# A change to a kernel

A Trainium2 kernel in Tile. Each change is traced through the code before it is run; then its result is given, and at the end why.

## The inputs

From the reference program:

~~~python
D_MODEL = 2048
BATCH = 1
SEQ = 256
DEPTH = 1
DEC_BATCH = 8
DEC_SEQ = 4
PAST_LEN = 256
PAGE_SIZE = 128
D_RNN = D_MODEL // 2
RNN_BLOCKS = 8
RNN_BLK = D_RNN // RNN_BLOCKS
RNN_CONV = 4
LRU_C = 8.0
HEAD_DIM = 128
D_ATT = D_MODEL // 2
N_HEADS = D_ATT // HEAD_DIM
N_KV = 2
HPG = N_HEADS // N_KV
KV_W = 2 * N_KV * HEAD_DIM
CMP_BLOCK = 32
CMP_STRIDE = 16
SLC_BLOCK = 64
TOPK = 8
WINDOW = 512
WIN_Q_BLOCK = 128
D_FF = 3 * D_MODEL
FFN_CONV = 3
D_IN = 2 * D_RNN + D_ATT + 3 * KV_W + 3 * N_HEADS + 2 * D_MODEL
RMS_EPS = 1e-6
NEG = -1e30
FORCE = 1e9
kernel_name = 'hawk_nsa_convffn_step'
~~~

The reference program's inputs, by name, type and shape:

~~~text
x_prompt: float32 [1, 256, 2048]
x_sample: float32 [8, 4, 2048]
cache_kv_cmp: float32 [1, 20, 128, 2, 2, 128]
cache_kv_slc: float32 [1, 20, 128, 2, 2, 128]
cache_kv_win: float32 [1, 8, 256, 2, 2, 128]
state_rnn_h: float32 [1, 8, 1024]
state_rnn_conv: float32 [1, 8, 3, 1024]
state_ffn_conv: float32 [1, 8, 2, 6144]
page_table: int32 [8, 2]
norm_mix: float32 [1, 2048]
w_in: float32 [1, 2048, 8728]
rnn_conv_w: float32 [1, 4, 1024]
rnn_conv_b: float32 [1, 1024]
rnn_wa: float32 [1, 8, 128, 128]
rnn_ba: float32 [1, 1024]
rnn_wx: float32 [1, 8, 128, 128]
rnn_bx: float32 [1, 1024]
rnn_lambda: float32 [1, 1024]
cmp_w: float32 [1, 2, 32, 128, 128]
cmp_pos: float32 [1, 2, 32, 128]
w_proj_rnn: float32 [1, 1024, 2048]
w_proj_att: float32 [1, 1024, 2048]
w_out: float32 [1, 2048, 2048]
norm_ffn: float32 [1, 2048]
ffn_w_gate: float32 [1, 2048, 6144]
ffn_w_up: float32 [1, 2048, 6144]
ffn_conv_w: float32 [1, 3, 6144]
ffn_conv_b: float32 [1, 6144]
ffn_w_down: float32 [1, 6144, 2048]
norm_final: float32 [2048]
~~~

## The kernel

This version passes the check below. Parts that the changes do not touch are left out, as marked.

~~~python
import math
from contextlib import ExitStack
import numpy as np
import concourse.bass as bass
import concourse.tile as tile
from concourse import mybir
from concourse._compat import with_exitstack
F32 = mybir.dt.float32
F32R = mybir.dt.float32r
BF16 = mybir.dt.bfloat16
I32 = mybir.dt.int32
AF = mybir.ActivationFunctionType
ALU = mybir.AluOpType
AX = mybir.AxisListType
PSUM = bass.MemoryType.PSUM
P = 128
D = 2048
NP = 256
NB = 8
TS = 4
NS = NB * TS
N = NP + NS
KD = D // P
DR = 1024
RB = DR // P
NH = 8
NG = 2
HPG = NH // NG
DFF = 6144
FB = DFF // P
NPOOL = 20
EPS = 1e-6
BIG = 1e30
SC = 1.0 / math.sqrt(P)
RW = 3 + NP + NB * (3 + TS)
RC = RW - 3
FW = 2 + NP + NB * (2 + TS)
FC = FW - 2
RS = 320
SLOPE = [2.0 ** -(h + 1) for h in range(NH)]
V_GM, V_GF, V_GL = 0, 16, 32
V_CW, V_CB, V_BA, V_BX, V_LAM = 48, 80, 88, 96, 104
V_FW, V_FB = 112, 256
V_N = 304
C_ID, C_NDP, C_NDC, C_CM, C_SL = 0, 128, 512, 544, 576
C_NDS, C_NDSC, C_SLR, C_REP, C_MP, C_RM = 584, 872, 1000, 1002, 1130, 1134
C_N = 1142
def constants():
# ... lines 49 to 51 left out
    for o, t0, n in ((0, 0, 128), (128, 128, 256)):
        d = (t[:, None] + t0) - np.arange(n)[None, :]
        c[:, C_NDP + o:C_NDP + o + n] = np.where(d >= 0, -d, -BIG)
    for tb in range(2):
        n = np.arange(16)
        d = (t[:, None] + tb * 128) - (16 * n + 31)[None, :]
        ok = (d >= 0) & (n < 15)[None, :]
        c[:, C_NDC + 16 * tb:C_NDC + 16 * tb + 16] = np.where(ok, -d, -BIG)
        c[:, C_CM + 16 * tb:C_CM + 16 * tb + 16] = ok
    c[:, C_SL:C_SL + 8] = np.array(SLOPE)[None, :]
    b, p, s = t // 16, (t // 4) % 4, t % 4
    c[:, C_NDS:C_NDS + 256] = -(256 + s[:, None] - np.arange(256)[None, :])
    kb, ks = np.arange(NS) // TS, np.arange(NS) % TS
    ok = (b[:, None] == kb[None, :]) & (ks[None, :] <= s[:, None])
    c[:, C_NDS + 256:C_NDS + 288] = np.where(ok, -(s[:, None] - ks[None, :]), -BIG)
    kb, kn = t // 16, t % 16
    ok = (b[:, None] == kb[None, :]) & (kn < 15)[None, :]
    c[:, C_NDSC:C_NDSC + 128] = np.where(ok, -(256 + s[:, None] - (16 * kn + 31)[None, :]), -BIG)
    for g in range(NG):
        c[:, C_SLR + g] = np.array(SLOPE)[g * HPG + p]
# ... lines 72 to 76 left out
def body(ctx, tc, a, o):
    nc = tc.nc
    V, S, G, T = nc.vector, nc.scalar, nc.gpsimd, nc.tensor
    ctx.enter_context(tc.manual_schedule())
    cst = ctx.enter_context(tc.tile_pool(name="cst", bufs=1))
    wt = ctx.enter_context(tc.tile_pool(name="wt", bufs=3))
    hp = ctx.enter_context(tc.tile_pool(name="hp", bufs=1))
    tmp = ctx.enter_context(tc.tile_pool(name="tmp", bufs=2))
    ps = ctx.enter_context(tc.tile_pool(name="ps", bufs=2, space=PSUM))
    def bank(tag, bufs):
        return lambda: ps.tile([P, 512], F32, tag=tag, name="ps_" + tag, bufs=bufs)
    psg, pss, pst, pso, psb = bank("g", 2), bank("s", 2), bank("t", 1), bank("o", 1), bank("b", 2)
    def pool(name, side="left", bufs=1):
        cm = tc.tile_pool(name=name, bufs=bufs, side=side, reuse_waits="tile")
        return cm, cm.__enter__()
    def close(cm):
        cm.__exit__(None, None, None)
    def w_tiles(src, shape=(8, P)):
        raw = wt.tile([P, *shape], F32, tag="raw", name="raw", bufs=4)
        if src is not None:
            nc.sync.dma_start(raw, src)
        return raw
    def w_parts(raw):
        shape = list(raw.shape)
        wh = wt.tile(shape, F32R, tag="wh", name="wh", bufs=3)
        wl = wt.tile(shape, F32R, tag="wl", name="wl", bufs=3)
        return wh, wl
# ... lines 104 to 107 left out
    GN = len(srcs) - 1
# ... lines 109 to 118 left out
    def load_w():
        i = at_[0]
        at_[0] += 1
        while len(ready) < min(i + 3, len(srcs)):
# ... lines 123 to 126 left out
            if n == GN:
                w = wt.tile([P, KD, 64], F32R, tag="wh", name="wg2", bufs=3)
                V.memset(w[:, :, 24:32].bitcast(F32), 0.0)
                ready.append((w[:, :, 0:24], w[:, :, 32:56], w))
            else:
                ready.append(w_parts(raws[n]))
            split(*ready[n][:2], raws[n])
        return ready[i]
    def split(hi, lo, src, eng=V):
        S.activation(hi, src, AF.Copy)
        eng.tensor_sub(lo, src, hi.bitcast(F32))
    def split3(part, src):
        rest = ap.tile([P, 512], F32, tag="rest", name="rest", bufs=2)
        shape = part(0).shape
        r = rest[:, :int(np.prod(shape[1:]))]
        if len(shape) == 3:
            r = r.rearrange("p (a b) -> p a b", b=shape[2])
        elif len(shape) == 4:
            r = r.rearrange("p (a b c) -> p a b c", b=shape[2], c=shape[3])
        S.activation(part(0), src, AF.Copy)
        yield r
        S.activation(part(1), r, AF.Copy)
        V.tensor_sub(part(2), r, part(1))
    def mm3(out, wh, wl, xh, xl, first, last):
        T.matmul(out, wh, xh, start=first, stop=False)
        T.matmul(out, wh, xl, start=False, stop=False)
        T.matmul(out, wl, xh, start=False, stop=last)
    def unit(out, n, xh, xl):
        for i in range(n):
            wh, wl = load_w()
            for k in range(8):
                kk = 8 * i + k
                mm3(out, wh[:, k], wl[:, k], xh[:, kk], xl[:, kk], kk == 0, kk == 8 * n - 1)
            if i < n - 1:
                yield
    late = []
    def run(gens, side=None):
        n = 0
        for g in gens:
            old, late[:] = late[:], []
            for _ in g:
                for f in old:
                    f()
                old, late[:] = late[:], []
                for f in (side or {}).get(n, ()):
                    f()
                n += 1
            late[:] = old + late
    vec = cst.tile([P, V_N], F32, name="vec")
    cs = cst.tile([P, C_N], F32, name="cs")
    ones = cst.tile([P, P], F32, name="ones")
    V.memset(ones, 1.0)
    mhalf = cst.tile([P, 4], F32, name="mhalf")
    V.memset(mhalf, -0.5)
    warm = tmp.tile([P, 4], F32, tag="rt", name="warm", bufs=1)
    ident = cs[:, C_ID:C_ID + P]
    def vcol(c, j):
        return vec[:, c + j:c + j + 1]
    def rows(pool, k, name, off, tag=None):
        t = pool.tile([P, k, RS], F32R, tag=tag or name, name=name)
        return t[:, :, off:off + N]
    hh = rows(hp, KD, "hh", 0)
    gap = hp.tile([P, 48], F32, tag="gap", name="gap")
    hl = rows(hp, KD, "hl", 8)
    def norm_in(x, gcol, hi, lo):
        S.activation(hi, x, AF.Copy, scale=gcol)
        V.scalar_tensor_tensor(lo, x, gcol, hi.bitcast(F32), op0=ALU.mult, op1=ALU.subtract)
    def squares(acc, x, first):
        if first:
            G.tensor_mul(acc[:, :N], x, x)
        else:
            sq = tmp.tile([P, N], F32, tag="sx", name="sq", bufs=2)
            G.tensor_mul(sq, x, x)
            G.tensor_add(acc[:, :N], acc[:, :N], sq)
    def new_acc():
        acc = tmp.tile([P, 384], F32, tag="cv", name="acc")
        V.memset(acc[:, N:], 0.0)
        return acc
    def rms_sum(q, acc, first, last):
        for tb in range(3):
            T.matmul(q[:, tb:tb + 1], acc[:, tb * P:(tb + 1) * P], ones[:, 0:1], start=first and tb == 0, stop=last,
                     skip_group_check=True)
    def rms_root(q):
        ms = tmp.tile([P, 4], F32, tag="ms", name="ms", bufs=1)
        V.tensor_scalar(ms[:, :3], q[:, :3], 1.0 / D, EPS, op0=ALU.mult, op1=ALU.add)
        rt = tmp.tile([P, 4], F32, tag="rt", name="rt", bufs=1)
        G.tensor_tensor(rt[:, :3], ms[:, :3], mhalf[:, :3], op=ALU.pow)
        return rt
    def rms_bcast(rt):
        q = pss()
        for tb in range(3):
            n = min(P, N - tb * P)
            T.matmul(q[:, tb * P:tb * P + n], rt[:, tb:tb + 1].to_broadcast([P, P]), ident[:, :n], start=True, stop=True)
        return q
    def rms_rows(q):
        rb = tmp.tile([P, N], F32, tag="rb", name="rb", bufs=1)
        S.activation(rb, q[:, :N], AF.Copy)
        return rb
    def wake(q, n):
        for _ in range(n):
            T.matmul(q[:, :P], ones, ones, start=True, stop=True)
    zcm, zp = pool("zp")
    q_sb = zp.tile([P, NH, N], F32, name="q_sb")
    xcm, xp = pool("xp", side="right")
    acc = new_acc()
    acc2 = q_sb[:, 0:2]
# ... lines 233 to 235 left out
    def x_load(c):
        xc = xp.tile([P, 2, N], F32, tag="xc", name="xc", bufs=3)
        raw = w_tiles(None)
        for k0, k1 in ((0, 1), (1, 2)) if c < 2 else ((0, 2),):
            nc.sync.dma_start(xc[:, k0:k1], a["x"][:, 2 * c + k0:2 * c + k1])
            (nc.sync if c + k0 else nc.scalar).dma_start(raw[:, 4 * k0:4 * k1], a["wkc"][c][:, 4 * k0:4 * k1])
        if c == 5:
            nc.sync.dma_start(vec[:, KD:], a["vec"][:, KD:])
            nc.sync.dma_start(cs, a["cst"])
        return xc, raw
    def x_squares(c, xc):
        i = 0 if c == 0 else 2 + 2 * (c % 2)
        sq = q_sb[:, i:i + 2]
        S.activation(sq, xc, AF.Square)
        return sq
    prev = None
    for c in range(8):
        xc, raw = x_load(c)
        if c == 0:
            S.activation(warm, mhalf, AF.Copy)
        wh, wl = w_parts(raw)
        for k2 in range(2):
            k = 2 * c + k2
            if c == 0:
                w4 = slice(4 * k2, 4 * k2 + 4)
                V.tensor_copy(wh[:, w4], raw[:, w4])
                norm_in(xc[:, k2], vcol(V_GM, k), hh[:, k], hl[:, k])
                V.tensor_sub(wl[:, w4], raw[:, w4], wh[:, w4].bitcast(F32))
                continue
            norm_in(xc[:, k2], vcol(V_GM, k), hh[:, k], hl[:, k])
            if c == 1:
                w4 = slice(4 * k2, 4 * k2 + 4)
                split(wh[:, w4], wl[:, w4], raw[:, w4])
            elif k2 == 0:
                split(wh, wl, raw)
        if prev is not None and c > 1:
            V.tensor_add(acc2, acc2, prev)
        prev = x_squares(c, xc)
        for k2 in range(2):
            k = 2 * c + k2
            if c == 0:
                for n, (w, x) in enumerate(((wh, hh), (wh, hl), (wl, hh))):
                    for j in range(4):
                        T.matmul(kz[j][:, :N], w[:, 4 * k2 + j], x[:, k], start=k == 0 and n == 0, stop=False)
            else:
                for j in range(4):
                    mm3(kz[j][:, :N], wh[:, 4 * k2 + j], wl[:, 4 * k2 + j], hh[:, k], hl[:, k], False, k == KD - 1)
    close(xcm)
    ycm, yp = pool("yp")
    kcm, kp = pool("kp", side="right")
    kv = [(yp if i else kp).tile([P, 4, N], F32, name=f"kv{i}") for i in range(3)]
    gt = yp.tile([56, N], F32, name="gt")
    kc = [yp.tile([P, NG, 9, 16], F32, name=f"kc{c}") for c in range(2)]
    yh = yp.tile([P, RB, N], F32R, name="yh")
    yl = yp.tile([P, RB, N], F32R, name="yl")
    rcm, rp = pool("rp", side="right")
    xr = rp.tile([P, RB, RW], F32, name="xr")
    gr = rp.tile([P, RB, N], F32, name="gr")
    st = rp.tile([P, RB, NB, 3], F32, name="st")
    h0 = rp.tile([P, RB, NB], F32, name="h0")
    A = rp.tile([P, RB, RW], F32, name="A")
    B = rp.tile([P, RB, RW], F32, name="B")
    C = rp.tile([P, RB, RW], F32, name="C")
    orn = rp.tile([P, RB, 36], F32, name="orn")
    nc.sync.dma_start(st, a["rcs"])
    nc.sync.dma_start(h0, a["rh0"])
    rb = None
    def samp(t):
        return t[:, :, 3 + NP:].rearrange("p k (b t) -> p k b t", t=3 + TS)
    def ptok(t):
        return t.rearrange("p (b t) -> p b t", t=TS)
# ... lines 307 to 310 left out
    def xr_out(j, q):
        V.tensor_mul(xr[:, j, 3:3 + NP], q[:, :NP], rb[:, :NP])
        V.tensor_mul(xs[:, j, :, 3:], ptok(q[:, NP:N]), ptok(rb[:, NP:]))
    qx = [psg(), psg()]
    lam = vec[:, V_LAM:V_LAM + 8]
    lt = [rp.tile([P, 8], F32, name=f"lt{i}") for i in range(6)]
    sp4 = rp.tile([P, 8], F32, name="sp4")
    mone = rp.tile([P, 1], F32, name="mone")
    V.memset(mone, -1.0)
    def r_lam0():
        V.tensor_scalar(lt[0], lam, -1.0, None, op0=ALU.mult)
        V.tensor_tensor(lt[1], lam, lt[0], op=ALU.min)
        S.activation(lt[2], lt[1], AF.Exp)
    def r_lam1():
        V.tensor_scalar(lt[3], lt[2], 2.0, None, op0=ALU.add)
        V.reciprocal(lt[3], lt[3])
        V.tensor_mul(lt[3], lt[3], lt[2])
        V.tensor_mul(lt[4], lt[3], lt[3])
        V.tensor_scalar(lt[5], lt[4], 1.0 / 19.0, None, op0=ALU.mult)
        for n in (17, 15, 13, 11, 9, 7, 5, 3):
            V.scalar_tensor_tensor(lt[5], lt[5], 1.0 / n, lt[4], op0=ALU.add, op1=ALU.mult)
        V.scalar_tensor_tensor(lt[5], lt[5], 1.0, lt[3], op0=ALU.add, op1=ALU.mult)
        V.tensor_scalar(lt[0], lt[0], 0.0, 4.0, op0=ALU.max, op1=ALU.mult)
        V.scalar_tensor_tensor(sp4, lt[5], 8.0, lt[0], op0=ALU.mult, op1=ALU.add)
# ... lines 335 to 355 left out
    pt_i = cst.tile([1, 2 * NB], I32, name="pt_i")
    nc.sync.dma_start(pt_i, a["pt"])
    pages = []
    def page(i):
        return bass.ds(pages[i], 1)
    def unit_xr(j):
        q = psg()
        yield from unit(q[:, :N], 2, hh, hl)
        xr_out(j, q)
        yield
    def unit_gr(j):
        q = psg()
        yield from unit(q[:, :N], 2, hh, hl)
        V.tensor_mul(gr[:, j], q[:, :N], rb)
        yield
    def unit_q(j):
        q = psg()
        yield from unit(q[:, :N], 2, hh, hl)
        V.scalar_tensor_tensor(q_sb[:, j], q[:, :N], SC / SLOPE[j], rb, op0=ALU.mult, op1=ALU.mult)
        yield
    def unit_kv(br, j):
        q = psg()
        yield from unit(q[:, :N], 2, hh, hl)
        V.tensor_mul(kv[br][:, j], q[:, :N], rb)
        if j == 3:
            nc.gpsimd.dma_start(o[f"kv{br}"], kv[br])
        yield
    cvs = {}
    def r_conv0(j):
        cv = tmp.tile([P, RC], F32, tag="cv", name="cv")
        S.activation(cv, xr[:, j, 3:3 + RC], AF.Identity, scale=vcol(V_CW + 24, j), bias=vcol(V_CB, j))
        wab = rp.tile([P, 2, P], F32, tag="wab", name="wab", bufs=2)
        nc.gpsimd.dma_start(wab, a["wab"][j])
        cvs[j] = cv, wab
    def r_conv1(j):
        cv = cvs[j][0]
        for w in range(3):
            V.scalar_tensor_tensor(cv, xr[:, j, w:w + RC], vcol(V_CW + 8 * w, j), cv, op0=ALU.mult, op1=ALU.add)
    def r_parts(j):
        cv, wab = cvs[j]
        cvp = [rp.tile([P, RC], F32R, tag=f"cv{i}", name=f"cv{i}", bufs=2) for i in range(2)]
        wp = [rp.tile([P, 2, P], F32R, tag=f"wab{i}", name=f"wab{i}", bufs=2) for i in range(2)]
        split(*cvp, cv, G)
        split(*wp, wab, G)
        cvs[j] = cv, wp, cvp
    def r_gate0(j):
        cv, wp, cvp = cvs[j]
        q = pss(), pss()
        for i in range(2):
            mm3(q[i][:, :RC], wp[0][:, i], wp[1][:, i], *cvp, True, True)
        cvs[j] = cv, *q
    def r_gate1(j):
        cv, pr, pi = cvs[j]
        S.activation(A[:, j, :RC], pr[:, :RC], AF.Sigmoid, bias=vcol(V_BA, j))
        S.activation(C[:, j, :RC], pi[:, :RC], AF.Sigmoid, bias=vcol(V_BX, j))
        S.activation(A[:, j, :RC], A[:, j, :RC], AF.Tanh, scale=sp4[:, j:j + 1])
        G.tensor_mul(C[:, j, :RC], C[:, j, :RC], cv)
        G.tensor_scalar(B[:, j, :RC], A[:, j, :RC], 1.0, None, op0=ALU.add)
    def r_gate2(j):
        V.reciprocal(B[:, j, :RC], B[:, j, :RC])
    def r_gate3(j):
        S.activation(B[:, j, :RC], B[:, j, :RC], AF.Identity, scale=2.0, bias=mone)
    def r_sqrt(j):
        S.activation(A[:, j:j + 2, :RC], A[:, j:j + 2, :RC], AF.Sqrt)
    def r_gelu(j):
        S.activation(gr[:, j:j + 2], gr[:, j:j + 2], AF.Gelu_apprx_tanh)
    def r_scan0(j):
        V.scalar_tensor_tensor(A[:, j, :RC], B[:, j, :RC], 1.0, A[:, j, :RC], op0=ALU.add, op1=ALU.mult)
        V.tensor_mul(A[:, j, :RC], A[:, j, :RC], C[:, j, :RC])
    def r_scan1(j):
        V.tensor_tensor_scan(C[:, j, :NP], B[:, j, :NP], A[:, j, :NP], 0.0, op0=ALU.mult, op1=ALU.add)
    def r_samples():
        for t in range(TS):
            pv = h0 if t == 0 else samp(C)[:, :, :, t - 1]
            V.tensor_mul(samp(C)[:, :, :, t], samp(B)[:, :, :, t], pv)
            V.tensor_add(samp(C)[:, :, :, t], samp(C)[:, :, :, t], samp(A)[:, :, :, t])
        G.tensor_copy(orn[:, :, 0:1], C[:, :, NP - 1:NP])
        G.tensor_copy(orn[:, :, 1:9], samp(C)[:, :, :, TS - 1])
        G.tensor_copy(orn[:, :, 9:12], xr[:, :, NP:NP + 3])
        for j in range(RB):
            G.tensor_copy(orn[:, j, 12:36].rearrange("p (b t) -> p b t", t=3), xs[:, j, :, TS:TS + 3])
        nc.gpsimd.dma_start(o["rnn"], orn)
    def r_out0(j):
        y = gr[:, j]
        V.tensor_mul(y[:, :NP], C[:, j, :NP], y[:, :NP])
        V.tensor_mul(ptok(y[:, NP:]), samp(C)[:, j, :, 0:TS], ptok(y[:, NP:]))
    def r_out1(j):
        split(yh[:, j], yl[:, j], gr[:, j])
    side = {}
    def at(n, f, *args):
        side.setdefault(n, []).append(lambda: f(*args))
    for j in range(RB):
        for i, f in ((0, r_conv0), (1, r_conv1), (2, r_parts), (3, r_gate0), (4, r_gate1), (6, r_gate2), (7, r_gate3)):
# ... lines 449 to 457 left out
    at(37, r_samples)
    run([unit_xr(j) for j in range(2, RB)] + [unit_gr(j) for j in range(RB)] + [unit_q(j) for j in range(NH)], side)
    close(rcm)
    ccm, cp = pool("cp", side="right")
    zero = cp.tile([P, 2], F32R, name="zero")
    V.memset(zero.bitcast(F32), 0.0)
    pos = cp.tile([P, 2, 32], F32, name="pos")
    nc.gpsimd.dma_start(pos, a["pos"])
    def cmp_load(c, b):
        if not pages:
            pages.extend(nc.sync.value_load(pt_i[0:1, i:i + 1], min_val=0, max_val=NPOOL - 1) for i in range(2 * NB))
        sg = cp.tile([P, 2, 16, 16], F32, tag="sg", name="sg", bufs=8)
        for pg in range(2):
            nc.sync.dma_start(sg[:, pg], a["cmp"][page(2 * b + pg), c].rearrange("o p l n -> (o p) l n"))
        sgs[c, b] = sg
    sgs, chs = {}, {}
    def cmp_rows(t, b):
        return t[:, :, 2:290].rearrange("p l (a x s) -> p a l x s", a=2, s=9)[:, :, :, :, b]
    def cmp_prompt(t, g):
        return t[:, :, 2:290].rearrange("p l (n g s) -> p l n g s", g=2, s=9)[:, :, :, g, 8]
    def cmp_tiles(c, lh):
        ch = cp.tile([P, 8, 292], F32R, tag="ch", name="ch", bufs=2)
        cl = cp.tile([P, 8, 292], F32R, tag="cl", name="cl", bufs=2)
        l0 = 8 * lh
        for g in range(NG):
            split(cmp_prompt(ch, g), cmp_prompt(cl, g),
                  kv[0][:, c * 2 + g, :NP].rearrange("p (n l) -> p l n", l=16)[:, l0:l0 + 8, :])
        for k in range(2):
            for g in range(2):
                split(ch[:, :, 290 * k + g], cl[:, :, 290 * k + g], pos[:, c, 16 * k + l0:16 * k + l0 + 8])
        chs[c, lh] = ch, cl
    def cmp_split(c, lh, b):
        (ch, cl), sg = chs[c, lh], sgs[c, b]
        split(cmp_rows(ch, b), cmp_rows(cl, b), sg[:, :, 8 * lh:8 * lh + 8, :])
# ... lines 492 to 506 left out
                yield
    def cmp_out(c, pc):
        pb = tmp.tile([P, 2], F32, tag="pb", name="pb")
        V.tensor_copy(pb, pc[:, 0:2])
        V.tensor_add(pb, pc[:, 272:274], pb)
        for g in range(NG):
            V.tensor_scalar(kc[c][:, g, :, 0:15], pc[:, 2:272].rearrange("p (n g s) -> p s n g", s=9, g=2)[:, :, :, g],
                            pb[:, 0:1], None, op0=ALU.add)
    def unit_gn():
        w = load_w()[2]
        q = psg()
        for k in range(KD):
            T.matmul(q[:56, :N], w[:, k, 0:56], hh[:, k], start=k == 0, stop=False)
            T.matmul(q[:56, :N], w[:, k, 0:56], hl[:, k], start=False, stop=k == KD - 1)
        V.tensor_mul(gt, q[:56, :N], rb[:56])
        yield
    V.memset(kc[0], 0.0)
    V.memset(kc[1], 0.0)
    side = {}
    at(0, cmp_tiles, 0, 0)
    at(1, cmp_tiles, 0, 1)
    for b in range(NB):
        at(b, cmp_load, 0, b)
        at(3 + b, cmp_split, 0, 0, b)
        at(3 + b, cmp_split, 0, 1, b)
        at(8 + b, cmp_load, 1, b)
    at(13, cmp_tiles, 1, 0)
    at(17, cmp_tiles, 1, 1)
    for b in range(NB):
        at(14 + b // 2, cmp_split, 1, 0, b)
        at(18 + b // 2, cmp_split, 1, 1, b)
    run([unit_kv(1, j) for j in range(4)] + [unit_kv(2, 0), unit_kv(2, 1), unit_cmp(0), unit_kv(2, 2), unit_kv(2, 3),
                                             unit_gn(), unit_cmp(1)], side)
    close(ccm)
    close(kcm)
    mcm, mp = pool("mp", side="right")
    mA = mp.tile([P, KD, N], F32, name="mA")
    acm, ap = pool("ap")
    def unit_gate(w, j):
        q = psg()
        yield from unit(q[:, :N], 2, hh, hl)
        th = tmp.tile([P, N], F32, tag="th", name="th")
        V.tensor_mul(th, q[:, :N], rb)
        S.activation(th, th, AF.Tanh, scale=0.5)
        return th
    def part_a(j):
        th = yield from unit_gate(a["wga"], j)
        yield
        q = psg()
        yield from unit(q[:, :N], 1, yh, yl)
        V.scalar_tensor_tensor(mA[:, j], th, 1.0, q[:, :N], op0=ALU.add, op1=ALU.mult)
        yield
    gts = ap.tile([P, 3, 24], F32, name="gts")
    gs = ap.tile([P, 6], F32, name="gs")
    def p_gates():
        gq = pst()
        V.memset(gts, 0.0)
        for tb in range(3):
            n = min(P, N - tb * P)
            T.transpose(gq[:n, tb * 64:tb * 64 + 56], gt[:, tb * P:tb * P + n], ident[:56, :56])
        for tb in range(3):
            n = min(P, N - tb * P)
            S.activation(gts[:n, tb], gq[:n, tb * 64:tb * 64 + 24], AF.Copy)
            V.tensor_add(gts[:n, tb], gq[:n, tb * 64 + 32:tb * 64 + 56], gts[:n, tb])
        S.activation(gts, gts, AF.Tanh, scale=0.5)
        V.tensor_scalar(gts, gts, 0.5, 0.5, op0=ALU.mult, op1=ALU.add)
    def p_rows():
        gq = pst()
        T.matmul(gq[:, :24], cs[:NS, C_REP:C_REP + P], gts[:NS, 2], start=True, stop=True)
        so = tmp.tile([P, NB, 16], F32, tag="sx", name="so", bufs=2)
        gsr = so.rearrange("p a b -> p (a b)")[:, :24].rearrange("p (x h) -> p x h", h=HPG)
        V.tensor_mul(gsr, gq[:, :24].rearrange("p (x h) -> p x h", h=HPG),
                     cs[:, C_MP:C_MP + HPG].unsqueeze(1).to_broadcast([P, 6, HPG]))
        V.tensor_reduce(gs, gsr, axis=AX.X, op=ALU.add)
    qs = ap.tile([P, NG, NB, 16], F32, name="qs")
    qr = ap.tile([P, NG, NB, 3, 16], BF16, name="qr")
    def p_queries():
        for g in range(NG):
            V.tensor_copy(qs[:, g].rearrange("p b (h t) -> p b h t", t=TS),
                          q_sb[:, g * HPG:(g + 1) * HPG, NP:].rearrange("p h (b t) -> p b h t", t=TS))
    def p_queries3():
        for g in range(NG):
            for r in split3(lambda x: qr[:, g, :, x], qs[:, g]):
                V.tensor_sub(r, qs[:, g], qr[:, g, :, 0])
    vn = ap.tile([P, 2, NG, 2, P], F32, name="vn")
    vs = ap.tile([NS, 2, NG, P], F32, name="vs")
    def p_values(br, g):
        q = psb()
        for tb in range(2):
            T.transpose(q[:, tb * P:(tb + 1) * P], kv[br][:, 2 + g, tb * P:(tb + 1) * P], ident)
        T.transpose(q[:NS, 256:384], kv[br][:, 2 + g, NP:], ident)
        S.activation(vn[:, br - 1, g], q[:, :256].rearrange("p (b e) -> p b e", b=2), AF.Copy)
        S.activation(vs[:, br - 1, g], q[:NS, 256:384], AF.Copy)
    vcs = ap.tile([P, NG, P], F32, name="vcs")
    vcp = ap.tile([P, NH, P], F32, name="vcp")
    def p_cmp_copy():
        vr = pct[:, :P].rearrange("p (h n) -> p h n", n=16)
        for h in range(NH):
            G.tensor_copy(vr[:, h], kc[1][:, h // HPG, 8])
    def p_cmp_values():
        vr = pct[:, :P].rearrange("p (h n) -> p h n", n=16)
        q = pss()
        for g in range(NG):
            T.transpose(q[:, P + g * P:2 * P + g * P], kc[1][:, g, 0:8].rearrange("p b n -> p (b n)"), ident)
        T.transpose(q[:, 0:P], vr.rearrange("p h n -> p (h n)"), ident)
        rest = ap.tile([P, 512], F32, tag="rest", name="vc", bufs=2)
        S.activation(rest[:, :P], q[:, :P], AF.Copy)
        G.tensor_mul(vcp, rest[:, :P].unsqueeze(1).to_broadcast([P, NH, P]),
                     cs[:, C_RM:C_RM + NH].unsqueeze(2).to_broadcast([P, NH, P]))
        S.activation(vcs, q[:, P:3 * P].rearrange("p (g e) -> p g e", g=2), AF.Copy)
    pcs = ap.tile([P, 2, NH, 16], F32, name="pcs")
    t16 = ap.tile([P, 2, NH], F32, name="t16")
    pct = ap.tile([P, NP], F32, name="pct")
    def p_cmp_score(h0):
        if h0 == 0:
            sx["pc"] = pss()
        for h in range(h0, h0 + 2):
            for tb in range(2):
                T.matmul(sx["pc"][:, tb * 128 + h * 16:tb * 128 + h * 16 + 16], q_sb[:, h, tb * P:(tb + 1) * P],
                         kc[0][:, h // HPG, 8], start=True, stop=True)
    def p_cmp_soft():
        q = sx["pc"]
        for tb in range(2):
            V.tensor_add(pcs[:, tb], q[:, tb * 128:tb * 128 + 128].rearrange("p (h n) -> p h n", n=16),
                         cs[:, C_NDC + 16 * tb:C_NDC + 16 * tb + 16].unsqueeze(1).to_broadcast([P, NH, 16]))
        V.tensor_reduce(t16, pcs, axis=AX.X, op=ALU.max)
        for tb in range(2):
            G.tensor_sub(pcs[:, tb], pcs[:, tb], t16[:, tb].unsqueeze(2).to_broadcast([P, NH, 16]))
            G.tensor_mul(pcs[:, tb], pcs[:, tb], cs[:, C_SL:C_SL + 8].unsqueeze(2).to_broadcast([P, NH, 16]))
    def p_cmp_exp():
        S.activation(pcs, pcs, AF.Exp)
    def p_cmp_mask():
        def rows(tb):
            return cs[:, C_CM + 16 * tb:C_CM + 16 * tb + 16].unsqueeze(1).to_broadcast([P, NH, 16])
        for tb in range(2):
            G.tensor_mul(pcs[:, tb], pcs[:, tb], rows(tb))
    def p_cmp_norm():
        V.tensor_reduce(t16, pcs, axis=AX.X, op=ALU.add)
        V.tensor_scalar(t16, t16, 1e-30, None, op0=ALU.max)
        V.reciprocal(t16, t16)
        V.tensor_mul(t16, t16, gts[:, 0:2, 0:8])
        for tb in range(2):
            G.tensor_mul(pcs[:, tb], pcs[:, tb], t16[:, tb].unsqueeze(2).to_broadcast([P, NH, 16]))
    def p_cmp_turn():
        q = pss()
        for tb in range(2):
            T.transpose(q[:, tb * P:(tb + 1) * P], pcs[:, tb].rearrange("p h n -> p (h n)"), ident)
        S.activation(pct, q[:, :NP], AF.Copy)
    def soft0(key, sp, segs, nd, scale, gates):
        pr = ap.tile([P, 384], F32, tag="pr", name="pr", bufs=5)
        both = ap.tile([P, 4], F32, tag="mx", name="mx", bufs=5)
        mx, sm = both[:, 0:2], both[:, 2:4]
        for i, (s0, s1) in enumerate(segs):
            V.tensor_tensor_reduce(pr[:, s0:s1], sp[:, s0:s1], nd[:, s0:s1], 1.0, -3e38, op0=ALU.add, op1=ALU.max,
                                   accum_out=mx[:, i:i + 1])
        V.tensor_scalar(mx[:, :len(segs)], mx[:, :len(segs)], scale, -1.0, op0=ALU.mult, op1=ALU.mult)
        sx[key] = pr, mx, sm, segs, scale, gates
    def soft1(key):
        pr, mx, sm, segs, scale, gates = sx[key]
        for i, (s0, s1) in enumerate(segs):
            S.activation(pr[:, s0:s1], pr[:, s0:s1], AF.Exp, scale=scale, bias=mx[:, i:i + 1], accum_out=sm[:, i:i + 1])
    def soft2(key):
        pr, mx, sm, segs, scale, gates = sx[key]
        n = len(segs)
        V.tensor_scalar(sm[:, :n], sm[:, :n], 1e-30, None, op0=ALU.max)
        V.reciprocal(sm[:, :n], sm[:, :n])
        V.tensor_mul(sm[:, :n], sm[:, :n], gates)
    def soft3(key):
        pr, mx, sm, segs, scale, gates = sx[key]
        for i, (s0, s1) in enumerate(segs):
            S.activation(pr[:, s0:s1], pr[:, s0:s1], AF.Copy, scale=sm[:, i:i + 1])
    sx, pts, heads, pTs = {}, {}, {}, {}
    def h_score(h, br):
        g = h // HPG
        sp = pss()
        kT = kv[br][:, g]
        T.matmul(sp[:, 0:128], q_sb[:, h, 0:P], kT[:, 0:P], start=True, stop=True)
        T.matmul(sp[:, 128:384], q_sb[:, h, P:NP], kT[:, 0:NP], start=True, stop=True)
        soft0((h, br), sp, ((0, 128), (128, 384)), cs[:, C_NDP:C_NDP + 384], SLOPE[h], gts[:, 0:2, br * 8 + h])
    def h_turn(h, br):
        q = pst()
        for i in range(3):
            T.transpose(q[:, i * P:(i + 1) * P], sx[h, br][0][:, i * P:(i + 1) * P], ident)
        pTs[h, br] = ap.tile([P, 384], F32, tag="pT", name="pT", bufs=2)
        S.activation(pTs[h, br], q[:, :384], AF.Copy)
    def h_value(h, br):
        g = h // HPG
        if br == 1:
            heads[h] = pso()
        ot, pT = heads[h], pTs[h, br]
        T.matmul(ot[:, :NP], vn[:, br - 1, g, 0], pT[:, 0:NP], start=br == 1, stop=False)
        T.matmul(ot[:, P:NP], vn[:, br - 1, g, 1], pT[:, NP:384], start=False, stop=False)
        if br == 2:
            T.matmul(ot[:, :NP], vcp[:, h], pct, start=False, stop=True)
            S.activation(q_sb[:, h, :NP], ot[:, :NP], AF.Copy)
    def kslc(t, b):
        for pg in range(2):
            nc.sync.dma_start(t[:, pg], a["slk"][page(2 * b + pg)].rearrange("o p g t -> (o p) g t"))
    def vslc(t, b):
        for pg in range(2):
            nc.sync.dma_start(t[:, pg], a["slv"][page(2 * b + pg)].rearrange("o p g t -> (o p) g t"))
    def kwin(t, b):
        nc.sync.dma_start(t, a["wik"][b])
    def vwin(t, b):
        nc.sync.dma_start(t, a["wiv"][b])
    def s_load(kind, load, b):
        sx["raw", kind, b] = ap.tile([P, 2, NG, P], F32, tag="kt", name="kt", bufs=2)
        load(sx["raw", kind, b], b)
    def s_parts0(kind, b):
        raw = sx["raw", kind, b]
        k3 = ap.tile([P, 3, 2, NG, P], BF16, tag="k3", name="k3", bufs=3)
        g = split3(lambda x: k3[:, x], raw)
        G.tensor_sub(next(g), raw, k3[:, 0])
        sx[kind, b] = k3, g
    def s_parts1(kind, b):
        k3, g = sx[kind, b]
        for _ in g:
            pass
    def s_key(br, b):
        if b == 3:
            sx["ss"] = ap.tile([P, NG, 2, NB, 16], F32, tag="ss", name="ss")
        if b % 4 == 0:
            sx["s"] = [psb(), psb()]
        k3 = sx[f"k{br}", b][0]
        for g in range(NG):
            sT = sx["s"][g][:, :384].rearrange("p (a b x r) -> p a b x r", a=2, b=4, x=3)
            for pg in range(2):
                for x in range(3):
                    T.matmul(sT[:, pg, b % 4], k3[:, x, pg, g], qr[:, g, b], start=x == 0, stop=x == 2)
        if b % 4 == 3:
            for g in range(NG):
                sT = sx["s"][g][:, :384].rearrange("p (a b x r) -> p a b x r", a=2, b=4, x=3)
                V.tensor_reduce(sx["ss"][:, g, :, b - 3:b + 1], sT.rearrange("p a b x r -> p a b r x"), axis=AX.X,
                                op=ALU.add)
    def s_soft(br, g):
        ss = sx["ss"][:, g].rearrange("p a b r -> p (a b r)")
        sp = pss()
        for pg in range(2):
            T.transpose(sp[:, pg * P:(pg + 1) * P], ss[:, pg * P:(pg + 1) * P], ident)
        T.matmul(sp[:, 256:288], qs[:, g].rearrange("p b r -> p (b r)"), kv[br][:, g, NP:], start=True, stop=True)
        soft0(("p", br, g), sp, ((0, 288),), cs[:, C_NDS:C_NDS + 288], cs[:, C_SLR + g:C_SLR + g + 1],
              gs[:, br * 2 + g:br * 2 + g + 1])
    def s_turn(br, g):
        pr = sx["p", br, g][0]
        q = pss()
        for pg in range(2):
            T.transpose(q[:, pg * P:(pg + 1) * P], pr[:, pg * P:(pg + 1) * P], ident)
        T.transpose(q[:NS, 256:384], pr[:, 256:288], ident)
        pT = ap.tile([P, 2, NB, 3, 16], BF16, tag=f"pTs{br}{g}", name="pTs")
        pN = ap.tile([NS, NB, 16], F32, tag=f"pNs{br}{g}", name="pNs")
        src = q[:, :256].rearrange("p (a b r) -> p a b r", a=2, r=16)
        gen = split3(lambda x: pT[:, :, :, x], src)
        r = next(gen)
        V.tensor_copy(pN, q[:NS, 256:384].rearrange("p (b r) -> p b r", r=16))
        V.tensor_sub(r, src, pT[:, :, :, 0])
        pts[br, g] = (pT, pN, gen)
    def s_turn1(br, g):
        for _ in pts[br, g][2]:
            pass
    def s_cmp_soft(g):
        sp = pss()
        T.matmul(sp[:, :P], qs[:, g].rearrange("p b r -> p (b r)"), kc[0][:, g, 0:8].rearrange("p b n -> p (b n)"),
                 start=True, stop=True)
        soft0(("c", g), sp, ((0, 128),), cs[:, C_NDSC:C_NDSC + P], cs[:, C_SLR + g:C_SLR + g + 1], gs[:, g:g + 1])
    pcT = ap.tile([P, NG, NB, 16], F32, name="pcT")
    def s_cmp_turn():
        qt = pss()
        for g in range(NG):
            T.transpose(qt[:, g * P:(g + 1) * P], sx["c", g][0][:, :P], ident)
        V.tensor_copy(pcT, qt[:, :256].rearrange("p (g b r) -> p g b r", g=2, r=16))
    def s_first():
        sx["o"] = [psb()[:, :384].rearrange("p (b x r) -> p b x r", b=NB, x=3) for _ in range(NG)]
        for g in range(NG):
            ot = sx["o"][g]
            T.matmul(ot[:, :, 0], vcs[:, g], pcT[:, g], start=True, stop=False, skip_group_check=True)
            T.matmul(ot[:, :, 0], vs[:, 0, g], pts[1, g][1], start=False, stop=False, skip_group_check=True)
    def s_first2():
        for g in range(NG):
            T.matmul(sx["o"][g][:, :, 0], vs[:, 1, g], pts[2, g][1], start=False, stop=False, skip_group_check=True)
    def s_value(br, b):
        v3 = sx[f"v{br}", b][0]
        for g in range(NG):
            for pg in range(2):
                for x in range(3):
                    T.matmul(sx["o"][g][:, b], v3[:, x, pg, g], pts[br, g][0][:, pg, b], start=False,
                             stop=br == 2 and pg == 1 and x == 2, skip_group_check=True)
    def s_last():
        for g in range(NG):
            dst = q_sb[:, g * HPG:(g + 1) * HPG, NP:].rearrange("p h (b t) -> p b h t", t=TS)
            so = tmp.tile([P, NB, 16], F32, tag="sx", name="so", bufs=2)
            S.activation(so, sx["o"][g][:, :, 2], AF.Copy)
            V.tensor_add(so, sx["o"][g][:, :, 1], so)
            V.tensor_add(dst, sx["o"][g][:, :, 0].rearrange("p b (h t) -> p b h t", t=TS),
                         so.rearrange("p b (h t) -> p b h t", t=TS))
    side = {}
    at(0, p_queries)
    at(0, p_values, 1, 0)
    at(1, p_values, 1, 1)
    at(0, p_gates)
    at(1, p_queries3)
    at(2, p_values, 2, 0)
    at(3, p_values, 2, 1)
    for i in range(4):
        at(i, p_cmp_score, 2 * i)
    at(3, p_cmp_soft)
    at(3, p_cmp_copy)
    at(4, p_rows)
    at(5, p_cmp_exp)
    at(6, p_cmp_mask)
    at(6, p_cmp_values)
    at(8, p_cmp_norm)
    at(10, p_cmp_turn)
    for br, kind, load, n in ((1, "k1", kslc, 1), (2, "k2", kwin, 11), (1, "v1", vslc, 26), (2, "v2", vwin, 34)):
        for b in range(NB):
            m = n + b + (b // 4 if kind[0] == "k" else 0)
            at(m + 5, s_key if kind[0] == "k" else s_value, br, b)
    for i in range(2 * NH):
        n, h, br = 4 + int(i * 2.5), i // 2, 1 + i % 2
        at(n, h_score, h, br)
        at(n + 1, soft1, (h, br))
        at(n + 2, soft2, (h, br))
        at(n + 3, soft3, (h, br))
        at(n + 5, h_turn, h, br)
        at(n + 6, h_value, h, br)
    for g in range(NG):
        for n, key, first, last in ((15 + 2 * g, ("p", 1, g), (s_soft, 1, g), (s_turn, 1, g)),
                                    (25 + 2 * g, ("p", 2, g), (s_soft, 2, g), (s_turn, 2, g)),
                                    (7 + g, ("c", g), (s_cmp_soft, g), None)):
            at(n, *first)
            at(n + 1, soft1, key)
            at(n + 2, soft2, key)
            at(n + 3, soft3, key)
            if last:
                at(n + 5, *last)
                at(n + 6, s_turn1, *last[1:])
    at(12, s_cmp_turn)
    side.setdefault(30, []).insert(0, s_first)
    side.setdefault(38, []).insert(0, s_first2)
    for br, kind, load, n in ((1, "k1", kslc, 1), (2, "k2", kwin, 11), (1, "v1", vslc, 26), (2, "v2", vwin, 34)):
        for b in range(NB):
            m = n + b + (b // 4 if kind[0] == "k" else 0)
            at(m + 3, s_parts1, kind, b)
            at(m + 2, s_parts0, kind, b)
            at(m + 1, s_load, kind, load, b)
    at(46, s_last)
    run([part_a(j) for j in range(KD)], side)
    close(acm)
    close(ycm)
    fcm, fp = pool("fp", side="right")
    x2 = fp.tile([P, KD, N], F32, name="x2")
    fco = fp.tile([P, FB, 18], F32, name="fco")
    for c in range(4):
        nc.gpsimd.dma_start(x2[:, 4 * c:4 * c + 4], a["x"][:, 4 * c:4 * c + 4])
    fst = fp.tile([P, FB, 2 * NB], F32, name="fst")
    nc.gpsimd.dma_start(fst, a["fst"])
    ucm, up = pool("up")
    mh = rows(up, KD, "mh", 32)
    ml = rows(up, KD, "ml", 24)
    oh = rows(up, NH, "oh", 32)
    ol = rows(up, NH, "ol", 24)
    def o_parts():
        for h in range(NH):
            split(oh[:, h], ol[:, h], q_sb[:, h])
    def part_b(j):
        th = yield from unit_gate(a["wgb"], j)
        yield
        q = psg()
        yield from unit(q[:, :N], 1, oh, ol)
        m = tmp.tile([P, N], F32, tag="sx", name="m", bufs=2)
        V.scalar_tensor_tensor(m, th, 1.0, q[:, :N], op0=ALU.add, op1=ALU.mult)
        G.tensor_add(m, m, mA[:, j])
        late.append(lambda: split(mh[:, j], ml[:, j], m))
        yield
    run([part_b(j) for j in range(KD)], {0: [o_parts]})
    h2h = rows(hp, KD, "h2h", 0, "hh")
    h2l = rows(hp, KD, "h2l", 8, "hl")
    acc = new_acc()
    def unit_o(j):
        q = psg()
        yield from unit(q[:, :N], 2, mh, ml)
        V.scalar_tensor_tensor(x2[:, j], q[:, :N], 0.5, x2[:, j], op0=ALU.mult, op1=ALU.add)
        late.append(lambda: o_next(j))
        yield
    def o_next(j):
        norm_in(x2[:, j], vcol(V_GF, j), h2h[:, j], h2l[:, j])
        squares(acc, x2[:, j], j == 0)
    run([unit_o(j) for j in range(KD)])
    close(ucm)
    close(zcm)
    gcm, gp = pool("gp")
    gh = rows(gp, FB // 2, "gh", 32)
    gl = rows(gp, FB // 2, "gl", 24)
    def ffn_gate(f, qg):
        u = tmp.tile([P, FW], F32, tag="sx", name="u", bufs=2)
        us = u[:, 2 + NP:].rearrange("p (b t) -> p b t", t=2 + TS)
        G.memset(u[:, 0:2], 0.0)
        if 8 <= f < 8 + NB:
            nc.gpsimd.dma_start(o["win"][f - 8], a["win"][f - 8])
        G.tensor_copy(us[:, :, 0:2], fst[:, f].rearrange("p (b t) -> p b t", t=2))
        V.tensor_mul(u[:, 2:2 + NP], qg[:, :NP], rb[:, :NP])
        V.tensor_mul(us[:, :, 2:], ptok(qg[:, NP:N]), ptok(rb[:, NP:]))
        cv = tmp.tile([P, FW], F32, tag="cv", name="cv")
        S.activation(cv[:, :FC], u[:, 2:2 + FC], AF.Identity, scale=vcol(V_FW + 96, f), bias=vcol(V_FB, f))
        G.tensor_copy(fco[:, f, 0:2], u[:, NP:NP + 2])
        G.tensor_copy(fco[:, f, 2:18].rearrange("p (b t) -> p b t", t=2), us[:, :, TS:TS + 2])
        late.append(lambda: ffn_conv(f, u, cv))
        return cv
    def ffn_conv(f, u, cv):
        for w in range(2):
            V.scalar_tensor_tensor(cv[:, :FC], u[:, w:w + FC], vcol(V_FW + 48 * w, f), cv[:, :FC], op0=ALU.mult, op1=ALU.add)
        S.activation(cv[:, :FC], cv[:, :FC], AF.Gelu_apprx_tanh)
    def ffn_up(i, qu, cv):
        t = tmp.tile([P, N], F32, tag="th", name="t")
        V.tensor_mul(t, qu[:, :N], rb)
        V.tensor_mul(t[:, :NP], t[:, :NP], cv[:, :NP])
        V.tensor_mul(ptok(t[:, NP:]), ptok(t[:, NP:]), cv[:, 2 + NP:].rearrange("p (b t) -> p b t", t=2 + TS)[:, :, 0:TS])
        late.append(lambda: split(gh[:, i], gl[:, i], t))
    def unit_ffn(f, i):
        qg = psg()
        yield from unit(qg[:, :N], 2, h2h, h2l)
        cv = ffn_gate(f, qg)
        yield
        qu = psg()
        yield from unit(qu[:, :N], 2, h2h, h2l)
        ffn_up(i, qu, cv)
        yield
    def flush():
        for f in late:
            f()
        late.clear()
    q0 = psg()
    g = unit(q0[:, :N], 2, h2h, h2l)
    next(g)
    flush()
    for _ in g:
        pass
    qn = pst()
    rms_sum(qn, acc, True, True)
    rt = rms_root(qn)
    q1 = psg()
    g = unit(q1[:, :N], 2, h2h, h2l)
    next(g)
    qb = rms_bcast(rt)
    for _ in g:
        pass
    rb = rms_rows(qb)
    cv = ffn_gate(0, q0)
    flush()
    ffn_up(0, q1, cv)
    def unit_d(hf, j, post):
        q = psg()
        yield from unit(q[:, :N], 3, gh, gl)
        V.tensor_add(x2[:, j], q[:, :N], x2[:, j])
        if post:
            post(j)
        yield
    run([unit_ffn(f, f) for f in range(1, FB // 2)])
    run([unit_d(0, j, None) for j in range(KD)])
    run([unit_ffn(f, f - FB // 2) for f in range(FB // 2, FB)])
    nc.gpsimd.dma_start(o["ffn"], fco)
    acc = new_acc()
    ex = tmp.tile([P, 384], F32, tag="cv", name="ex")
    V.memset(ex[:, N:], 0.0)
    def post(j):
        if j == KD - 1:
            S.activation(ex[:, :N], x2[:, j], AF.Square)
        else:
            squares(acc, x2[:, j], j == 0)
        S.activation(x2[:, j], x2[:, j], AF.Copy, scale=vcol(V_GL, j))
    run([unit_d(1, j, post) for j in range(KD)])
    qn = pst()
    rms_sum(qn, acc, True, False)
    rms_sum(qn, ex, False, True)
    wake(psg(), 5)
    rt = rms_root(qn)
    q = rms_bcast(rt)
    rb = rms_rows(rms_bcast(rt))
    for n, (eng, j0, j1) in enumerate(((V, 0, 1), (V, 1, 2), (V, 2, 3), (G, 3, 4), (V, 4, 6), (G, 6, 7), (V, 7, 9), (V, 9, 11),
                                       (G, 11, 12), (V, 12, 14), (V, 14, 15), (V, 15, 16))):
        y = x2[:, j0:j1]
        eng.tensor_mul(y, y, (rb if eng is G else q[:, :N]).unsqueeze(1).to_broadcast([P, j1 - j0, N]))
        (nc.sync, nc.scalar)[n % 2].dma_start(o["y"][:, j0:j1], y)
    close(gcm)
    close(fcm)
    close(mcm)
def _ca(v):
    return np.ascontiguousarray(v)
def _blocks(w):
    k, m = w.shape
    return _ca(w.reshape(k // 1024, 8, P, m // P, P).transpose(3, 0, 2, 1, 4))
def _cols(v, n):
    return v.reshape(n, P).T
def pack(i):
    f = {k: np.asarray(v) for k, v in i.items()}
# ... lines 1001 to 1040 left out
OUTS = {
# ... lines 1042 to 1044 left out
def unpack(g):
    y = g["y"].transpose(2, 1, 0).reshape(N, D)
    res = [_ca(y[:NP]).reshape(1, NP, D), _ca(y[NP:]).reshape(NB, TS, D)]
    kv = [g[f"kv{i}"].transpose(2, 1, 0).reshape(N, 2, NG, P) for i in range(3)]
    p = [_ca(k[:NP]).reshape(1, 1, NP, 2, NG, P) for k in kv]
    s = [_ca(k[NP:]).reshape(1, NB, TS, 2, NG, P) for k in kv]
    s[2] = np.concatenate([g["win"].reshape(1, NB, NP - TS, 2, NG, P), s[2]], 2)
    rn = g["rnn"].transpose(2, 1, 0).reshape(36, DR)
    ff = g["ffn"].transpose(2, 1, 0).reshape(18, DFF)
    p += [_ca(rn[0]).reshape(1, 1, DR), _ca(rn[9:12]).reshape(1, 1, 3, DR), _ca(ff[:2]).reshape(1, 1, 2, DFF)]
    s += [_ca(rn[1:9]).reshape(1, NB, DR), _ca(rn[12:]).reshape(1, NB, 3, DR), _ca(ff[2:]).reshape(1, NB, 2, DFF)]
    return tuple(res + p + s)
def kernel(**inputs):
# ... lines 1058 to 1062 left out
    for name, v in packed.items():
        arrays[f"in_{name}_dram"] = v
        a[name] = nc.dram_tensor(f"in_{name}_dram", v.shape, mybir.dt.from_np(v.dtype), kind="ExternalInput").ap()
    for name, shape in OUTS.items():
        o[name] = nc.dram_tensor(f"out_{name}_dram", shape, F32, kind="ExternalOutput").ap()
# ... lines 1068 to 1072 left out
~~~

## The check

Each version is built for the chip and then run in the instruction-level simulator with its race detector on. The run must end, and the outputs must be finite and agree with the reference within bounds. A version can fail by a data race, a semaphore race, a deadlock, NaN or inf, wrong values, a read of memory that it has not written, or a refusal by the build. The simulator fills memory that was never written with NaN and refuses most reads of bytes that still belong to an earlier tile. Tile gives a tile its slot at its first write; tiles of one tag take their slots in the order in which the code first writes them, while other ready work may be reordered; a deadlock over slots is found when the kernel is built.

## Change 1, to the kernel above

~~~diff
--- before.py
+++ after.py
@@ -653,8 +653,8 @@
             T.transpose(q[:, tb * P:(tb + 1) * P], pcs[:, tb].rearrange("p h n -> p (h n)"), ident)
         S.activation(pct, q[:, :NP], AF.Copy)
     def soft0(key, sp, segs, nd, scale, gates):
-        pr = ap.tile([P, 384], F32, tag="pr", name="pr", bufs=5)
-        both = ap.tile([P, 4], F32, tag="mx", name="mx", bufs=5)
+        pr = ap.tile([P, 384], F32, tag="pr", name="pr", bufs=4)
+        both = ap.tile([P, 4], F32, tag="mx", name="mx", bufs=4)
         mx, sm = both[:, 0:2], both[:, 2:4]
         for i, (s0, s1) in enumerate(segs):
             V.tensor_tensor_reduce(pr[:, s0:s1], sp[:, s0:s1], nd[:, s0:s1], 1.0, -3e38, op0=ALU.add, op1=ALU.max,
@@ -687,7 +687,7 @@
         q = pst()
         for i in range(3):
             T.transpose(q[:, i * P:(i + 1) * P], sx[h, br][0][:, i * P:(i + 1) * P], ident)
-        pTs[h, br] = ap.tile([P, 384], F32, tag="pT", name="pT", bufs=2)
+        pTs[h, br] = ap.tile([P, 384], F32, tag="pT", name="pT", bufs=1)
         S.activation(pTs[h, br], q[:, :384], AF.Copy)
     def h_value(h, br):
         g = h // HPG
@@ -714,7 +714,7 @@
         load(sx["raw", kind, b], b)
     def s_parts0(kind, b):
         raw = sx["raw", kind, b]
-        k3 = ap.tile([P, 3, 2, NG, P], BF16, tag="k3", name="k3", bufs=3)
+        k3 = ap.tile([P, 3, 2, NG, P], BF16, tag="k3", name="k3", bufs=4)
         g = split3(lambda x: k3[:, x], raw)
         G.tensor_sub(next(g), raw, k3[:, 0])
         sx[kind, b] = k3, g
@@ -801,54 +801,54 @@
     side = {}
     at(0, p_queries)
     at(0, p_values, 1, 0)
-    at(1, p_values, 1, 1)
+    at(0, p_values, 1, 1)
     at(0, p_gates)
+    at(0, p_cmp_score, 0)
+    at(0, p_cmp_score, 2)
     at(1, p_queries3)
     at(2, p_values, 2, 0)
-    at(3, p_values, 2, 1)
-    for i in range(4):
-        at(i, p_cmp_score, 2 * i)
+    at(2, p_values, 2, 1)
+    at(2, p_rows)
+    at(2, p_cmp_score, 4)
+    at(2, p_cmp_score, 6)
     at(3, p_cmp_soft)
     at(3, p_cmp_copy)
-    at(4, p_rows)
+    at(4, p_cmp_values)
     at(5, p_cmp_exp)
     at(6, p_cmp_mask)
-    at(6, p_cmp_values)
     at(8, p_cmp_norm)
     at(10, p_cmp_turn)
-    for br, kind, load, n in ((1, "k1", kslc, 1), (2, "k2", kwin, 11), (1, "v1", vslc, 26), (2, "v2", vwin, 34)):
-        for b in range(NB):
-            m = n + b + (b // 4 if kind[0] == "k" else 0)
-            at(m + 5, s_key if kind[0] == "k" else s_value, br, b)
+    samples = ((1, "k1", kslc, 6), (2, "k2", kwin, 14), (1, "v1", vslc, 24), (2, "v2", vwin, 34))
     for i in range(2 * NH):
-        n, h, br = 4 + int(i * 2.5), i // 2, 1 + i % 2
+        n, h, br = 4 + 2 * (i + i // 4), i // 2, 1 + i % 2
         at(n, h_score, h, br)
         at(n + 1, soft1, (h, br))
         at(n + 2, soft2, (h, br))
         at(n + 3, soft3, (h, br))
-        at(n + 5, h_turn, h, br)
+        at(n + 4, h_turn, h, br)
         at(n + 6, h_value, h, br)
     for g in range(NG):
-        for n, key, first, last in ((15 + 2 * g, ("p", 1, g), (s_soft, 1, g), (s_turn, 1, g)),
-                                    (25 + 2 * g, ("p", 2, g), (s_soft, 2, g), (s_turn, 2, g)),
-                                    (7 + g, ("c", g), (s_cmp_soft, g), None)):
+        for n, key, first, last in ((14 + 2 * g, ("p", 1, g), (s_soft, 1, g), (s_turn, 1, g)),
+                                    (22 + 2 * g, ("p", 2, g), (s_soft, 2, g), (s_turn, 2, g)),
+                                    (6 + 2 * g, ("c", g), (s_cmp_soft, g), None)):
             at(n, *first)
             at(n + 1, soft1, key)
             at(n + 2, soft2, key)
             at(n + 3, soft3, key)
             if last:
-                at(n + 5, *last)
-                at(n + 6, s_turn1, *last[1:])
+                at(n + 4, *last)
+                at(n + 5, s_turn1, *last[1:])
     at(12, s_cmp_turn)
-    side.setdefault(30, []).insert(0, s_first)
-    side.setdefault(38, []).insert(0, s_first2)
-    for br, kind, load, n in ((1, "k1", kslc, 1), (2, "k2", kwin, 11), (1, "v1", vslc, 26), (2, "v2", vwin, 34)):
+    at(24, s_first)
+    at(34, s_first2)
+    for br, kind, load, n in samples:
         for b in range(NB):
-            m = n + b + (b // 4 if kind[0] == "k" else 0)
-            at(m + 3, s_parts1, kind, b)
-            at(m + 2, s_parts0, kind, b)
-            at(m + 1, s_load, kind, load, b)
-    at(46, s_last)
+            m = n + b // 2 * 2
+            at(m, s_key if kind[0] == "k" else s_value, br, b)
+            at(m - 2, s_parts1, kind, b)
+            at(m - 3, s_parts0, kind, b)
+            at(m - 4, s_load, kind, load, b)
+    at(42, s_last)
     run([part_a(j) for j in range(KD)], side)
     close(acm)
     close(ycm)
~~~

### Trace

1. The diff, in order.
   - `pr` and `mx`: bufs 5 to 4.
   - `pT`: bufs 2 to 1.
   - `k3`: bufs 3 to 4.
   - Schedule head: `p_values`, `p_cmp_score` and `p_rows` move earlier, and `p_cmp_values` goes from slot 6 to slot 4 (tag `rest`, PSUM tag s).
   - Heads: start slot `4 + 2 * (i + i // 4)`, turn at n+4 (was n+5).
   - Softmax groups: starts 14/16, 22/24 and 6/8, turn at n+4, `s_turn1` at n+5.
   - `s_first` moves to 24, `s_first2` to 34, `s_last` to 42.
   - Samples are loaded, split and multiplied in pairs: m = n + b//2*2, with load m-4, parts0 m-3, parts1 m-2, use m.
   - `rest` (bufs=2) and `kt` (bufs=2) are not altered.

2. Slots available. `part_a` yields once inside `unit(...,2)`, once after the gate, and once at its end, so 16 trips give n = 0..47. The last used slot is 42, so every callback runs. The lists run in the order of the `at` calls, and the samples loop is now the last one.

3. Space. `k3` grows by one buffer of 3*2*2*128*2 = 3072 bytes per partition. `pr` and `pT` each give back 384*4 = 1536 bytes, and `mx` gives back a little. The total does not grow.

4. `pr` with 4 buffers. Heads start at 4, 6, 8, 10, 14, 16, and so on. In slot s, `h_turn` of the head started at s-4 is listed before the new `h_score`, so two head tiles are live. Group c starts at 6 and 8 and is read at 12 by `s_cmp_turn`: slot 10 holds two heads and two c tiles, which is 4. At 12 there is no new head. At 16 there are heads 14 and 16 plus p groups 14 and 16, which is 4. At 18, `h_turn` of head 14 frees one before the head of 18 takes it, so the count is 4 again. The tag fits. `mx` is last read by `soft3`, earlier still.

5. `pT` with 1 buffer. `h_value(i)` is at n_i+6, and `h_turn(i+1)` is at n_i+6 at the earliest. The loop registers item i before i+1, so the reads come before the new first write. This closes.

6. `kt` and `k3`. In an even slot the samples' order is use(pair p), parts1(pair p+1), load(pair p+2). Each load pair takes both `kt` tiles, and parts0 in the next odd slot reads both (`S.activation(part(0), src)` and `G.tensor_sub`), before the next loads. `k3` pair p+1 is written at m-3, while pair p is used one slot later: 4 live tiles, 4 buffers. This closes.

7. PSUM tag b. The k1 keys take two banks at slot 6 (b=0) and reduce them at 8 (b=3), then again at 10 and 12. k2 does so at 14/16 and 18/20. `s_first` takes two at 24, ahead of `s_value` in that slot's list. `p_values` finishes by slot 2. `ss` of k1 is complete at 12 and read by `s_soft` at 14 and 16; the new `ss` is taken by k2 b=3 at 16, behind `s_soft(1, 1)` in the list. `pts[1, g]` is complete at 21, before 24, and `pts[2, g]` at 29, before 34. These close.

8. Is `rest` with 2 buffers enough for pairs? `split3` is a generator. `s_parts0` runs it to its yield, then `G.tensor_sub(next(g), raw, k3[:, 0])` is the first write of a `rest` tile. Its readers, `S.activation(part(1), r, AF.Copy)` and `V.tensor_sub(part(2), r, part(1))`, are issued only in `s_parts1`. For k1, n=6: b=0 and b=1 both have m=6, so both parts0 calls are in slot 3 and both parts1 calls in slot 4. After slot 3 both `rest` slots are held.

9. Slot 4 in list order begins with `at(4, p_cmp_values)`, then `h_score(0, 1)`, and only then, from the samples loop, `s_parts1("k1", 0)` and `s_parts1("k1", 1)`. `p_cmp_values` makes a third tile of the same tag, `ap.tile([P, 512], F32, tag="rest", name="vc", bufs=2)`, and first writes it by `S.activation(rest[:, :P], q[:, :P], AF.Copy)`. That write needs the slot of k1 b=0 released. The release needs that tile's `S.activation(part(1), r)`, which stands later on ScalarE. The Trainium skill states that the ScalarE queue is strict FIFO, so in written order the write waits for an instruction behind itself.

10. Could reordering lift the parts1 copy over the waiting write? It depends on nothing from `vc`, so a free scheduler could do it. The body, however, enters `tc.manual_schedule()`, which points to written order being kept; its exact rule is not shown, so some doubt stays. The old schedule held one parts0 tile at a time, with parts1(b) before parts0(b+1), so with `vc` or an `s_turn` tile its count reached exactly 2.

11. The same shape recurs. k2 b=6,7 have m=20: parts0 at 17, parts1 at 18. `s_turn(1, 0)` is at 14+4 = 18 and is listed earlier. Its `V.tensor_sub(r, src, pT[:, :, :, 0])` is the first write of a third `rest` tile on VectorE, ahead of the two parts1 subtractions there that would free a slot. Slots 26 and 28 repeat this with v1 pairs from 25 and 27 and `s_turn(2, g)`.

12. Other moved reads. `p_gates` at 0 fills `gts` before `p_rows` at 2, and `gs` is ready before slot 6. `p_cmp_copy` at 3 precedes `p_cmp_values` at 4, and `pct` is rewritten only at 10. `sx["pc"]` is made at 0 and filled by slot 2, before `p_cmp_soft` at 3. No stale data appears.

13. Weighing. Data flow, space and the reduced tags hold. The one fault is the `rest` tag: pairs hold both buffers across a slot boundary and a third tile is written before their readers, first at slot 4 and again at 18, 26 and 28. In written order this is a cycle over slots, expected to be found at build. Only reordering past the waiting write would save it.

Verdict before the run: it deadlocks (chance of passing: 14 in 100).

### Result

The version deadlocked.

~~~text
DeadlockException: Deadlock detected!
Tile vc_3744 (needed by I-3745, InstActivation from kernel.py::613) is waiting for a slot of tag 'rest' of pool 'ap' (bufs=2); all of that tag's slots are held by rest_3700, rest_3704.
Tile raw_3810 (needed by I-3811, InstDMACopy from kernel.py::97) is waiting for a slot of tag 'raw' (without tag= or offset=, a tile's tag is its name) of pool 'wt' (bufs=4); all of that tag's slots are held by raw_3591, raw_3654, raw_3707, raw_3767.
Tile ps_s_3853 (needed by I-3854, InstMatmult from kernel.py::768) is waiting for a slot of tag 's' of pool 'ps' (bufs=2); all of that tag's slots are held by ps_s_3740, ps_s_3845.
If the tiles on a line above must be live at the same time, raise bufs= for their tag or give some of them another tag.
  line 1068, in kernel: with tile.TileContext(nc) as tc:
~~~

## Trying a fix

Step 9 found this fault: `vc_3744`, written at line 613, is the third `rest` tile; the first sample pair holds both buffers as `rest_3700` and `rest_3704`, whose readers stand later in slot 4. Step 11 names the same slip at 18, 26 and 28.

~~~diff
--- before.py
+++ after.py
@@ -800,4 +800,8 @@
                          so.rearrange("p b (h t) -> p b h t", t=TS))
     side = {}
+    samples = ((1, "k1", kslc, 6), (2, "k2", kwin, 14), (1, "v1", vslc, 24), (2, "v2", vwin, 34))
+    for br, kind, load, n in samples:
+        for b in range(NB):
+            at(n + b // 2 * 2 - 2, s_parts1, kind, b)
     at(0, p_queries)
     at(0, p_values, 1, 0)
@@ -819,5 +823,4 @@
     at(8, p_cmp_norm)
     at(10, p_cmp_turn)
-    samples = ((1, "k1", kslc, 6), (2, "k2", kwin, 14), (1, "v1", vslc, 24), (2, "v2", vwin, 34))
     for i in range(2 * NH):
         n, h, br = 4 + 2 * (i + i // 4), i // 2, 1 + i % 2
@@ -846,5 +849,4 @@
             m = n + b // 2 * 2
             at(m, s_key if kind[0] == "k" else s_value, br, b)
-            at(m - 2, s_parts1, kind, b)
             at(m - 3, s_parts0, kind, b)
             at(m - 4, s_load, kind, load, b)
~~~

Each pair's `s_parts1` now opens its even slot, so both `rest` buffers are read out before `vc` or an `s_turn` tile is written. `s_turn1` in the odd slot still precedes the next `s_parts0`, so the count stays at 2. No space is added. `k3`, `kt`, `pr` and `pT` keep their order. The waits on `raw` and `ps_s` look like consequences of the blocked ScalarE copy; a hidden second cycle is the remaining risk. Chance of passing: 88 in 100.

The patched version passed the check.

The pass confirms that opening the even slots with `s_parts1` cures the fault for the check, and supports reading the `raw` and `ps_s` waits as consequences; it ran on no chip. Neither the part for slot 4 nor that for 18, 26 and 28 was tested alone. The forecast's "keep their order" is too broad for `k3`: the first writes and last reads of its tiles keep their order, but `s_parts1` now writes its parts ahead of `s_key` or `s_value` of the pair before. Those calls now stand behind it in the list.

## Why change 1 failed

A tag with two buffers admits a third tile only after all readers of an earlier one. Where an engine keeps its written order, as here under `tc.manual_schedule()`, none of those readers may stand behind the third tile's first write on the same engine, or depend on something that does. Here the readers `S.activation(part(1), r, AF.Copy)` of both held tiles stand behind the copy that first writes `vc`. The message names the waiting tile and the two that hold the slots; the order of the calls is read from the code, and the strict FIFO of ScalarE is from the Trainium skill. Before the change `s_parts0` handled one b per slot, so `vc` found the second buffer free.

On a chip. The build stops while the instructions are being ordered, so no program exists and nothing reaches a chip.

The trace in hindsight. Steps 8 and 9 decided it, and the message bears them out. One detail is false: step 2 says that the last used slot is 42. The last head, i=15, starts at 4 + 2*(15+3) = 40, so its `h_value` is at slot 46. That is still below 48, so every callback does run and the verdict is untouched.

Step 10 left open whether reordering under `tc.manual_schedule()` could lift the readers over the waiting copy. The result settles that it did not.

Step 11's further cycles at 18, 26 and 28 were not seen, since the build stopped earlier. The patched version rules them out by list order: `s_parts1` precedes `s_turn` in those slots. Its pass also supports steps 4 to 7 on `pr`, `pT`, `kt`, `k3` and PSUM, though the order inside an even slot that step 6 gives no longer holds: `s_parts1` of the next pair now comes before the use of the present one.

To carry over. When a reschedule starts two split generators in one slot, count the live tiles of their shared scratch tag across the slot boundary. Then check that enough of the calls that finish them are registered before any first write that would take the tag past its buffers.
